# Two-layer attention trunk (MLA plus stick-breaking): group projection emitted in steps between heads, later output split, and a separate scratch tag for the heads

A Trainium2 kernel in Tile, reviewed for correctness before it was run.

## The reference

~~~python
import math
import jax, jax.numpy as jnp
from jax import lax
import numpy as np
D_MODEL = 1024
BATCH = 1
SEQ = 512
DEPTH = 2
N_A = DEPTH // 2
N_B = DEPTH - N_A
PLE_DIM = 256
N_HEADS = 16
HEAD_DIM = 64
ROPE_DIM = 32
QK_DIM = HEAD_DIM + ROPE_DIM
Q_LORA = 384
KV_LORA = 256
MIX_WIDTH = N_HEADS * HEAD_DIM
MLA_IN = Q_LORA + KV_LORA + ROPE_DIM + MIX_WIDTH
SB_IN = 2 * MIX_WIDTH
ROPE_THETA = 10000.0
Q_BLOCK = 128
EPS = 1e-6
kernel_name = "yoco_mla_stickbreaking_hybrid"
def rmsnorm(x, g):
    xf = x.astype(jnp.float32)
    y = xf * lax.rsqrt(jnp.mean(xf * xf, axis=-1, keepdims=True) + EPS)
    return (y * g.astype(jnp.float32)).astype(x.dtype)
def rope(x, pos):
    half = ROPE_DIM // 2
    inv = 1.0 / (ROPE_THETA ** (jnp.arange(half, dtype=jnp.float32) / half))
    ang = pos.astype(jnp.float32)[..., None] * inv
    cos = jnp.cos(ang)[:, :, None, :]
    sin = jnp.sin(ang)[:, :, None, :]
    x1 = x[..., :half].astype(jnp.float32)
    x2 = x[..., half:].astype(jnp.float32)
    out = jnp.concatenate([x1 * cos - x2 * sin, x2 * cos + x1 * sin], axis=-1)
    return out.astype(x.dtype)
def _blocks(q):
    B, H, S, d = q.shape
    nb = S // Q_BLOCK
    return q.reshape(B, H, nb, Q_BLOCK, d).transpose(2, 0, 1, 3, 4), nb
def _unblocks(o):
    nb, B, H, qb, d = o.shape
    return o.transpose(1, 2, 0, 3, 4).reshape(B, H, nb * qb, d)
def causal_softmax_attention(q, k, v):
    S = q.shape[2]
    qb, nb = _blocks(q)
    s_idx = jnp.arange(S)
    scale = QK_DIM ** -0.5
    def one(args):
        qi, bi = args
        t_idx = bi * Q_BLOCK + jnp.arange(Q_BLOCK)
        logits = jnp.einsum('bhqd,bhkd->bhqk', qi, k,
                            preferred_element_type=jnp.float32) * scale
        mask = s_idx[None, :] <= t_idx[:, None]
        w = jax.nn.softmax(jnp.where(mask, logits, -jnp.inf), axis=-1)
        return jnp.einsum('bhqk,bhkd->bhqd', w.astype(v.dtype), v)
    return _unblocks(lax.map(one, (qb, jnp.arange(nb))))
def stick_breaking_attention(q, k, v):
    S = q.shape[2]
    qb, nb = _blocks(q)
    s_idx = jnp.arange(S)
    scale = HEAD_DIM ** -0.5
    def one(args):
        qi, bi = args
        t_idx = bi * Q_BLOCK + jnp.arange(Q_BLOCK)
        z = jnp.einsum('bhqd,bhkd->bhqk', qi, k,
                       preferred_element_type=jnp.float32) * scale
        mask = s_idx[None, :] < t_idx[:, None]
        log_beta = jax.nn.log_sigmoid(z)
        log_one_minus = jnp.where(mask, jax.nn.log_sigmoid(-z), 0.0)
        tail = lax.cumsum(log_one_minus, axis=log_one_minus.ndim - 1,
                          reverse=True) - log_one_minus
        a = jnp.where(mask, jnp.exp(log_beta + tail), 0.0)
        return jnp.einsum('bhqk,bhkd->bhqd', a.astype(v.dtype), v)
    return _unblocks(lax.map(one, (qb, jnp.arange(nb))))
def mla_layer(x, positions, ln_g, w_in, q_norm_g, kv_norm_g, w_q_up, w_kv_up,
              q_head_g, k_head_g, w_out):
    B, S, _ = x.shape
    h = rmsnorm(x, ln_g)
    proj = h @ w_in
    c_q, c_kv, k_rope, gate = jnp.split(
        proj, [Q_LORA, Q_LORA + KV_LORA, Q_LORA + KV_LORA + ROPE_DIM], axis=-1)
    q = (rmsnorm(c_q, q_norm_g) @ w_q_up).reshape(B, S, N_HEADS, QK_DIM)
    kv = (rmsnorm(c_kv, kv_norm_g) @ w_kv_up).reshape(B, S, N_HEADS, 2 * HEAD_DIM)
    k_nope, v = kv[..., :HEAD_DIM], kv[..., HEAD_DIM:]
    k = jnp.concatenate(
        [k_nope, jnp.broadcast_to(k_rope[:, :, None, :], (B, S, N_HEADS, ROPE_DIM))], axis=-1)
    q = rmsnorm(q, q_head_g)
    k = rmsnorm(k, k_head_g)
    q = jnp.concatenate([q[..., :HEAD_DIM], rope(q[..., HEAD_DIM:], positions)], axis=-1)
    k = jnp.concatenate([k[..., :HEAD_DIM], rope(k[..., HEAD_DIM:], positions)], axis=-1)
    o = causal_softmax_attention(q.transpose(0, 2, 1, 3), k.transpose(0, 2, 1, 3),
                                 v.transpose(0, 2, 1, 3))
    o = o.transpose(0, 2, 1, 3).reshape(B, S, MIX_WIDTH) * jax.nn.silu(gate)
    return x + o @ w_out
def sb_layer(x, k_sh, v_sh, ln_g, w_in, w_out):
    B, S, _ = x.shape
    h = rmsnorm(x, ln_g)
    q, gate = jnp.split(h @ w_in, [MIX_WIDTH], axis=-1)
    q = q.reshape(B, S, N_HEADS, HEAD_DIM).transpose(0, 2, 1, 3)
    o = stick_breaking_attention(q, k_sh, v_sh)
    o = o.transpose(0, 2, 1, 3).reshape(B, S, MIX_WIDTH) * jax.nn.silu(gate)
    return x + o @ w_out
def setup_inputs(seed: int = 0) -> dict:
    key = jax.random.key(seed)
    ks = jax.random.split(key, 24)
    def w(k, shape, fan_in):
        return jax.random.normal(k, shape, jnp.float32) * (fan_in ** -0.5)
    def gain(k, shape):
        return 1.0 + 0.02 * jax.random.normal(k, shape, jnp.float32)
    x = jax.random.normal(ks[0], (BATCH, SEQ, D_MODEL), jnp.float32)
    p = jax.random.normal(ks[1], (DEPTH, BATCH, SEQ, PLE_DIM), jnp.float32)
    offs = jax.random.randint(ks[2], (BATCH, 1), 0, 1024, dtype=jnp.int32)
    positions = offs + jnp.arange(SEQ, dtype=jnp.int32)[None, :]
    return {
        "x": x,
        "p": p,
        "positions": positions,
        "mla_ln_g": gain(ks[3], (N_A, D_MODEL)),
        "mla_w_in": w(ks[4], (N_A, D_MODEL, MLA_IN), D_MODEL),
        "mla_q_norm_g": gain(ks[5], (N_A, Q_LORA)),
        "mla_kv_norm_g": gain(ks[6], (N_A, KV_LORA)),
        "mla_w_q_up": w(ks[7], (N_A, Q_LORA, N_HEADS * QK_DIM), Q_LORA),
        "mla_w_kv_up": w(ks[8], (N_A, KV_LORA, N_HEADS * 2 * HEAD_DIM), KV_LORA),
        "mla_q_head_g": gain(ks[9], (N_A, QK_DIM)),
        "mla_k_head_g": gain(ks[10], (N_A, QK_DIM)),
        "mla_w_out": w(ks[11], (N_A, MIX_WIDTH, D_MODEL), MIX_WIDTH),
        "kv_ln_g": gain(ks[12], (D_MODEL,)),
        "w_kv_shared": w(ks[13], (D_MODEL, 2 * MIX_WIDTH), D_MODEL),
        "sb_ln_g": gain(ks[14], (N_B, D_MODEL)),
        "sb_w_in": w(ks[15], (N_B, D_MODEL, SB_IN), D_MODEL),
        "sb_w_out": w(ks[16], (N_B, MIX_WIDTH, D_MODEL), MIX_WIDTH),
        "ple_w_proj": w(ks[17], (DEPTH, PLE_DIM, D_MODEL), PLE_DIM),
        "ple_w_gate": w(ks[18], (DEPTH, D_MODEL, D_MODEL), D_MODEL),
    }
def reference(x, p, positions, mla_ln_g, mla_w_in, mla_q_norm_g, mla_kv_norm_g,
              mla_w_q_up, mla_w_kv_up, mla_q_head_g, mla_k_head_g, mla_w_out,
              kv_ln_g, w_kv_shared, sb_ln_g, sb_w_in, sb_w_out,
              ple_w_proj, ple_w_gate):
    B, S, _ = x.shape
    k_sh = v_sh = None
    for i in range(DEPTH):
        if i < N_A:
            x = mla_layer(x, positions, mla_ln_g[i], mla_w_in[i], mla_q_norm_g[i],
                          mla_kv_norm_g[i], mla_w_q_up[i], mla_w_kv_up[i],
                          mla_q_head_g[i], mla_k_head_g[i], mla_w_out[i])
        else:
            j = i - N_A
            x = sb_layer(x, k_sh, v_sh, sb_ln_g[j], sb_w_in[j], sb_w_out[j])
        x = x + jax.nn.sigmoid(x @ ple_w_gate[i]) * (p[i] @ ple_w_proj[i])
        if i == N_A - 1:
            kv = rmsnorm(x, kv_ln_g) @ w_kv_shared
            k_sh = kv[..., :MIX_WIDTH].reshape(B, S, N_HEADS, HEAD_DIM).transpose(0, 2, 1, 3)
            v_sh = kv[..., MIX_WIDTH:].reshape(B, S, N_HEADS, HEAD_DIM).transpose(0, 2, 1, 3)
    return x
_drawn_inputs = setup_inputs
def setup_inputs(seed=0):
    import zlib
    import numpy as np
    out = dict(_drawn_inputs(seed))
    spreads = {}
    factors = {'mla_ln_g': 8.0,
     'mla_q_norm_g': 8.0,
     'mla_kv_norm_g': 8.0,
     'mla_q_head_g': 8.0,
     'mla_k_head_g': 8.0,
     'kv_ln_g': 8.0,
     'sb_ln_g': 8.0}
    for name, (base, spread) in spreads.items():
        noise = np.random.default_rng([zlib.crc32(name.encode()), seed]).standard_normal(out[name].shape)
        drawn = base * np.exp(spread * noise) if base else spread * noise
        out[name] = __import__('jax').numpy.asarray(drawn.astype(out[name].dtype))
    for name, factor in factors.items():
        out[name] = (out[name] * factor).astype(out[name].dtype)
    return out
~~~

## The kernel before

This version deadlocked:

~~~text
DeadlockException: Deadlock detected!
Tile s323_1747 (needed by I-1748, InstMatmult from kernel.py::74) is waiting for a slot of tag 's' of pool 'pp' (bufs=2); all of that tag's slots are held by s315_1716, s319_1731.
Tile wh422_2169 (needed by I-2171, InstTensorCopy from kernel.py::81) is waiting for a slot of tag 'wh' of pool 'sp' (bufs=2); all of that tag's slots are held by wh296_1630, wh406_2090.
Tile A298_1634 (needed by I-1646, InstTensorCopy from kernel.py::356) is waiting for a slot of tag 'A' of pool 'sp' (bufs=8); all of that tag's slots are held by A156_1016, A157_1017, A172_1095, A173_1096, A230_1351, A278_1546, A282_1555, A283_1556.
Tile g307_1676 (needed by I-1677, InstMatmult from kernel.py::74) is waiting for a slot of tag 'g' of pool 'pp' (bufs=3); all of that tag's slots are held by g301_1637, g303_1650, g305_1663.
Tile ws653_3112 (needed by I-3113, InstDMACopy from kernel.py::86) is waiting for a slot of tag 'ws' of pool 'sp' (bufs=3); all of that tag's slots are held by ws421_2167, ws634_3030, ws645_3072.
If the tiles on a line above must be live at the same time, raise bufs= for their tag or give some of them another tag.
  line 642, in kernel: with tile.TileContext(nc) as tc:
~~~

~~~python
import concourse.bass as bass
from concourse import mybir
from concourse.masks import make_identity
F32 = mybir.dt.float32
F32R = mybir.dt.float32r
BF16 = mybir.dt.bfloat16
I32 = mybir.dt.int32
AF = mybir.ActivationFunctionType
ALU = mybir.AluOpType
AX = mybir.AxisListType
PSUM = bass.MemoryType.PSUM
DRAM = bass.MemoryType.DRAM
P = 128
S = 512
D = 1024
NK = D // P
NT = S // P
NH = 16
HD = 64
RD = 32
QK = HD + RD
QL = 384
KL = 256
GH = 4
NG = NH // GH
EPS = 1e-6
NEG = -1.0e30
NCOL = 29
C_LN, C_QN, C_KVN, C_KVLN, C_SBLN = 0, 8, 11, 13, 21
INV_FREQ = [1.0, 0.5623413324356079, 0.3162277638912201, 0.17782793939113617, 0.10000000149011612,
            0.05623412877321243, 0.03162277862429619, 0.017782794311642647, 0.009999999776482582,
            0.005623413249850273, 0.003162277862429619, 0.0017782794311642647, 0.0010000000474974513,
            0.000562341301701963, 0.0003162277862429619, 0.00017782794020604342]
TWO_PI_PARTS = (6.283203125, -1.7821788787841797e-05, 4.0e-09)
PTC = 1664
def _two_pi_parts():
    import math
    rest = 2.0 * math.pi
    parts = []
    for _ in range(2):
        e = math.floor(math.log2(abs(rest)))
        q = 2.0 ** (e - 11)
        c = round(rest / q) * q
        parts.append(c)
        rest -= c
    parts.append(rest)
    return parts
def f32(ap):
    return ap.bitcast(F32)
def trunk_kernel(tc, A):
    from contextlib import ExitStack
    with ExitStack() as ctx:
        Trunk(ctx, tc, A).run()
class Trunk:
    def __init__(self, ctx, tc, A):
        self.tc, self.nc, self.A = tc, tc.nc, A
        self.cp = ctx.enter_context(tc.tile_pool(name="cp", bufs=1))
        self.sp = ctx.enter_context(tc.tile_pool(name="sp", bufs=1))
        self.pp = ctx.enter_context(tc.tile_pool(name="pp", bufs=1, space=PSUM))
        self.dp = ctx.enter_context(tc.tile_pool(name="dp", bufs=1, space=DRAM))
        self.n = 0
    BUFS = {"A": 8, "B": 10, "qk": 12, "gate": 8, "v": 2, "f": 11, "ws": 3, "wh": 2, "wl": 2, "R": 1,
            "sm": 16, "smg": 2, "g": 3, "s": 2, "t": 2, "o": 1}
    def t(self, shape, dt, tag):
        self.n += 1
        return self.sp.tile(shape, dt, tag=tag, name=f"{tag}{self.n}", bufs=self.BUFS[tag])
    def ps(self, shape, tag):
        self.n += 1
        return self.pp.tile(shape, F32, tag=tag, name=f"{tag}{self.n}", bufs=self.BUFS[tag])
    def const(self, shape, dt, name):
        return self.cp.tile(shape, dt, tag=name, name=name)
    def mm3(self, ps, wh, wl, xh, xl, first, last):
        mm = self.nc.tensor.matmul
        mm(ps, lhsT=wh, rhs=xl, start=first, stop=False)
        mm(ps, lhsT=wh, rhs=xh, start=False, stop=False)
        mm(ps, lhsT=wl, rhs=xh, start=False, stop=last)
    def split_w(self, src, shape, lo_engine=None):
        nc = self.nc
        wh = self.t(shape, F32R, "wh")
        wl = self.t(shape, F32R, "wl")
        nc.scalar.copy(out=wh, in_=src)
        (lo_engine or nc.gpsimd).tensor_tensor(out=wl, in0=src, in1=f32(wh), op=ALU.subtract)
        return wh, wl
    def load_w(self, src, shape):
        ws = self.t(shape, F32, "ws")
        self.nc.sync.dma_start(out=ws, in_=src)
        return ws
    def split_act(self, src, tag, scale=None, lo_engine=None):
        nc = self.nc
        if tag == "A":
            pair = self.t([P, 2, S], F32R, tag)
            hi, lo = pair[:, 0], pair[:, 1]
        else:
            hi, lo = [self.t([P, S], F32R, x) for x in ((tag, tag) if isinstance(tag, str) else tag)]
        if scale is None:
            nc.scalar.copy(out=hi, in_=src)
            (lo_engine or nc.vector).tensor_tensor(out=lo, in0=src, in1=f32(hi), op=ALU.subtract)
        else:
            nc.scalar.activation(hi, src, AF.Copy, scale=scale)
            nc.vector.scalar_tensor_tensor(out=lo, in0=src, scalar=scale, in1=f32(hi), op0=ALU.mult, op1=ALU.subtract)
        return hi, lo
    def gemm(self, w_dram, acts, evac, gain=None):
        for m in range(w_dram.shape[0]):
            self.gemm_chunk(w_dram[m], m, acts, evac, gain)
    def gemm_chunk(self, w_dram, m, acts, evac, gain=None):
        nc = self.nc
        nk = len(acts)
        ws = self.load_w(w_dram, [P, nk, P])
        lo_engine = None
        if gain is not None:
            nc.gpsimd.tensor_tensor(out=ws, in0=ws, in1=gain.unsqueeze(2).to_broadcast((P, nk, P)), op=ALU.mult)
            lo_engine = nc.vector
        wh, wl = self.split_w(ws, [P, nk, P], lo_engine)
        ps = self.ps([P, S], "g")
        for k in range(nk):
            xh, xl = acts[k]
            self.mm3(ps, wh[:, k], wl[:, k], xh, xl, k == 0, k == nk - 1)
        evac(m, ps)
    def row_rsqrt(self, sq):
        nc = self.nc
        ps = self.ps([P, S], "o")
        nc.tensor.matmul(ps, lhsT=self.ones, rhs=sq, start=True, stop=True)
        r = self.t([P, S], F32, "R")
        nc.vector.tensor_scalar(out=r, in0=ps, scalar1=1.0 / D, scalar2=EPS, op0=ALU.mult, op1=ALU.add)
        nc.gpsimd.tensor_tensor(out=r, in0=r, in1=self.mhalf.to_broadcast((P, S)), op=ALU.pow)
        return r
    def setup(self):
        nc, A = self.nc, self.A
        self.ident = self.const([P, P], F32, "ident")
        make_identity(nc, self.ident)
        self.identb = self.const([P, P], BF16, "identb")
        nc.vector.tensor_copy(out=self.identb, in_=self.ident)
        self.ones = self.const([P, P], F32, "ones")
        nc.vector.memset(self.ones, 1.0)
        self.mhalf = self.const([P, 1], F32, "mhalf")
        nc.vector.memset(self.mhalf, -0.5)
        self.mask = self.const([P, S], F32, "mask")
        nc.gpsimd.memset(self.mask, 0.0)
        nc.gpsimd.affine_select(out=self.mask[:, S - P:S], in_=self.mask[:, S - P:S], pattern=[[-1, P]],
                                compare_op=ALU.is_ge, fill=NEG, base=0, channel_multiplier=1)
        self.maskb = self.const([P, P], BF16, "maskb")
        nc.gpsimd.memset(self.maskb, 0.0)
        nc.gpsimd.affine_select(out=self.maskb, in_=self.maskb, pattern=[[-1, P]],
                                compare_op=ALU.is_ge, fill=NEG, base=-1, channel_multiplier=1)
        self.pt = []
        for i in range(2):
            pair = []
            for nm in "hl":
                t = self.const([P, PTC], F32R, f"pt{nm}{i}")
                nc.vector.memset(f32(t[:, 3 * 384 + 256:3 * 384 + 384]), 0.0)
                pair.append(t)
            self.pt.append(pair)
    def load_small(self):
        nc, A = self.nc, self.A
        self.hg = self.const([QK, 2], F32, "hg")
        nc.sync.dma_start(out=self.hg, in_=A["head_cols"])
        self.grow = self.const([P, 2 * RD], F32, "grow")
        nc.sync.dma_start(out=self.grow, in_=A["rope_gains"].to_broadcast((P, 2 * RD)))
        self.pos = self.const([P, NT], I32, "pos")
        nc.sync.dma_start(out=self.pos, in_=A["positions"])
    def rope_tables(self):
        nc = self.nc
        v = nc.vector
        H = RD // 2
        shp = [P, NT, H]
        inv = self.const([P, H], F32, "inv")
        for i, f in enumerate(INV_FREQ):
            nc.gpsimd.memset(inv[:, i:i + 1], f)
        posf = self.const([P, NT], F32, "posf")
        v.tensor_copy(out=posf, in_=self.pos)
        r = self.const(shp, F32, "ang")
        v.tensor_tensor(out=r, in0=posf.unsqueeze(2).to_broadcast(shp), in1=inv.unsqueeze(1).to_broadcast(shp),
                        op=ALU.mult)
        magic = 1.5 * 2.0 ** 23
        k = self.const(shp, F32, "turn")
        kh = self.const(shp, F32, "turnh")
        v.tensor_scalar(out=k, in0=r, scalar1=0.15915494309189535, scalar2=magic, op0=ALU.mult, op1=ALU.add)
        v.tensor_scalar(out=k, in0=k, scalar1=-magic, scalar2=None, op0=ALU.add)
        v.tensor_scalar(out=kh, in0=k, scalar1=1.0 / 2048, scalar2=magic, op0=ALU.mult, op1=ALU.add)
        v.tensor_scalar(out=kh, in0=kh, scalar1=-magic, scalar2=2048.0, op0=ALU.add, op1=ALU.mult)
        v.tensor_tensor(out=k, in0=k, in1=kh, op=ALU.subtract)
        for c in _two_pi_parts():
            for q in (kh, k):
                v.scalar_tensor_tensor(out=r, in0=q, scalar=-c, in1=r, op0=ALU.mult, op1=ALU.add)
        lim = 3.1415925
        v.tensor_scalar(out=r, in0=r, scalar1=lim, scalar2=-lim, op0=ALU.min, op1=ALU.max)
        cos, sin = k, kh
        nc.scalar.activation(sin, r, AF.Sin)
        v.scalar_tensor_tensor(out=r, in0=r, scalar=-1.0, in1=r, op0=ALU.mult, op1=ALU.max)
        v.tensor_scalar(out=r, in0=r, scalar1=-1.0, scalar2=1.5707963267948966, op0=ALU.mult, op1=ALU.add)
        nc.scalar.activation(cos, r, AF.Sin)
        self.tabs = []
        for i in range(2):
            ct = self.const([P, NT, RD], F32, f"ct{i}")
            st = self.const([P, NT, RD], F32, f"st{i}")
            g1 = self.grow[:, i * RD:i * RD + H].unsqueeze(1).to_broadcast(shp)
            g2 = self.grow[:, i * RD + H:(i + 1) * RD].unsqueeze(1).to_broadcast(shp)
            v.tensor_tensor(out=ct[:, :, 0:H], in0=cos, in1=g1, op=ALU.mult)
            v.tensor_tensor(out=ct[:, :, H:RD], in0=cos, in1=g2, op=ALU.mult)
            v.scalar_tensor_tensor(out=st[:, :, 0:H], in0=sin, scalar=-1.0, in1=g2, op0=ALU.mult, op1=ALU.mult)
            v.tensor_tensor(out=st[:, :, H:RD], in0=sin, in1=g1, op=ALU.mult)
            self.tabs.append((ct, st))
    def rope(self, out, x, ct, st):
        nc = self.nc
        H = RD // 2
        t1 = self.t(list(x.shape), F32, "f")
        if len(x.shape) == 4:
            ct, st = [a.unsqueeze(2).to_broadcast(x.shape) for a in (ct, st)]
        lo, hi = [(slice(None),) * (len(x.shape) - 1) + (q,) for q in (slice(0, H), slice(H, RD))]
        nc.gpsimd.tensor_tensor(out=t1[lo], in0=x[hi], in1=st[lo], op=ALU.mult)
        nc.gpsimd.tensor_tensor(out=t1[hi], in0=x[lo], in1=st[hi], op=ALU.mult)
        nc.gpsimd.tensor_tensor(out=out, in0=x, in1=ct, op=ALU.mult)
        nc.gpsimd.tensor_tensor(out=out, in0=out, in1=t1, op=ALU.add)
    def mla_in(self):
        nc, A = self.nc, self.A
        gc = self.const([P, NCOL], F32, "gc")
        self.gc = gc
        nc.sync.dma_start(out=gc, in_=A["gain_cols"])
        MC = (QL + KL) // P
        acc = [self.ps([P, S], "g") for _ in range(3)] + [self.ps([P, S], "s") for _ in range(2)]
        xacts = []
        sqx = self.t([P, S], F32, "f")
        for k in range(NK):
            xs = self.t([P, S], F32, "f")
            nc.sync.dma_start(out=xs, in_=A["xT"][k])
            ws = self.load_w(A["w_c"][k], [P, QL + KL])
            if k == 0:
                wr = self.const([P, NK, RD], F32, "wr")
                wrh = self.const([P, NK, RD], F32R, "wrh")
                wrl = self.const([P, NK, RD], F32R, "wrl")
            xh, xl = self.split_act(xs, "A", scale=gc[:, C_LN + k:C_LN + k + 1])
            xacts.append((xh, xl))
            wh, wl = self.split_w(ws, [P, QL + KL])
            for m in range(MC):
                self.mm3(acc[m], wh[:, m * P:(m + 1) * P], wl[:, m * P:(m + 1) * P], xh, xl, k == 0, k == NK - 1)
            if k == 0:
                nc.scalar.activation(sqx, xs, AF.Square)
            else:
                sq = self.t([P, S], F32, "f")
                nc.scalar.activation(sq, xs, AF.Square)
                nc.gpsimd.tensor_tensor(out=sqx, in0=sqx, in1=sq, op=ALU.add)
        self.xacts = xacts
        nc.sync.dma_start(out=wr, in_=A["w_r"])
        self.load_small()
        sqs = []
        lats = []
        for m in range(MC):
            lats.append(self.split_act(acc[m], "B", scale=gc[:, C_QN + m:C_QN + m + 1]))
            if m in (0, QL // P):
                sq = self.t([P, S], F32, "f")
                nc.scalar.activation(sq, acc[m], AF.Square)
                sqs.append(sq)
            else:
                s2 = self.t([P, S], F32, "f")
                nc.scalar.activation(s2, acc[m], AF.Square)
                nc.gpsimd.tensor_tensor(out=sqs[-1], in0=sqs[-1], in1=s2, op=ALU.add)
        self.cq, self.ckv = lats[:QL // P], lats[QL // P:]
        nc.scalar.copy(out=wrh, in_=wr)
        nc.vector.tensor_tensor(out=wrl, in0=wr, in1=f32(wrh), op=ALU.subtract)
        kps = self.ps([P, NT, RD], "t")
        for t in range(NT):
            ts = slice(t * P, (t + 1) * P)
            for k in range(NK):
                xh, xl = xacts[k]
                self.mm3(kps[:, t], xh[:, ts], xl[:, ts], wrh[:, k], wrl[:, k],
                         k == 0, k == NK - 1)
        sps = self.ps([P, 3, NT], "o")
        for i, sq in enumerate([sqx] + sqs):
            for t in range(NT):
                nc.tensor.matmul(sps[:, i, t:t + 1], lhsT=sq[:, t * P:(t + 1) * P], rhs=self.ones[:, 0:1],
                                 start=True, stop=True)
        st = self.const([P, 3, NT], F32, "stats")
        v = nc.vector
        v.tensor_copy(out=st, in_=sps)
        w = self.const([P, 8, NT], F32, "statw")
        vx, vq, vkv, exx, euq, t0, skv2, krc = [w[:, i] for i in range(8)]
        v.tensor_scalar(out=vx, in0=st[:, 0], scalar1=1.0 / D, scalar2=EPS, op0=ALU.mult, op1=ALU.add)
        v.tensor_scalar(out=exx, in0=vx, scalar1=EPS, scalar2=None, op0=ALU.mult)
        v.scalar_tensor_tensor(out=vq, in0=st[:, 1], scalar=1.0 / QL, in1=exx, op0=ALU.mult, op1=ALU.add)
        v.scalar_tensor_tensor(out=vkv, in0=st[:, 2], scalar=1.0 / KL, in1=exx, op0=ALU.mult, op1=ALU.add)
        v.tensor_scalar(out=euq, in0=vq, scalar1=EPS, scalar2=None, op0=ALU.mult)
        self.euq = euq
        sx = self.const([P, 2, NT], F32, "sxkv")
        nc.gpsimd.tensor_tensor(out=sx[:, 0], in0=vx, in1=self.mhalf.to_broadcast((P, NT)), op=ALU.pow)
        nc.gpsimd.tensor_tensor(out=sx[:, 1], in0=vkv, in1=self.mhalf.to_broadcast((P, NT)), op=ALU.pow)
        self.sx, self.skv = sx[:, 0], sx[:, 1]
        v.scalar_tensor_tensor(out=skv2, in0=self.skv, scalar=1.0 / QK, in1=self.skv, op0=ALU.mult, op1=ALU.mult)
        self.skv2 = skv2
        kr = self.const([P, NT, RD], F32, "kr")
        v.tensor_copy(out=kr, in_=kps)
        ksq = self.t([P, NT, RD], F32, "f")
        v.tensor_tensor(out=ksq, in0=kr, in1=kr, op=ALU.mult)
        v.tensor_reduce(t0, ksq, axis=AX.X, op=ALU.add)
        v.tensor_tensor(out=krc, in0=self.sx, in1=self.sx, op=ALU.mult)
        v.scalar_tensor_tensor(out=krc, in0=krc, scalar=1.0 / QK, in1=t0, op0=ALU.mult, op1=ALU.mult)
        v.tensor_scalar(out=krc, in0=krc, scalar1=EPS, scalar2=None, op0=ALU.add)
        self.krc = krc
        self.R1 = self.row_rsqrt(sqx)
        self.rope_tables()
        self.krot = self.const([P, NT, RD], F32, "krot")
        self.rope(self.krot, kr, *self.tabs[1])
        hs = self.const([QK, 1], F32, "hs")
        nc.vector.memset(hs, QK ** -0.5)
        nc.vector.scalar_tensor_tensor(out=hs[0:HD], in0=self.hg[0:HD, 0:1], scalar=QK ** -0.5,
                                       in1=self.hg[0:HD, 1:2], op0=ALU.mult, op1=ALU.mult)
        self.hs = hs
    def gate_evac(self, R):
        nc = self.nc
        def evac(m, ps):
            g = self.t([P, S], F32, "gate")
            nc.vector.tensor_tensor(out=g, in0=ps, in1=R, op=ALU.mult)
            sg = self.t([P, S], F32, "f")
            nc.scalar.activation(sg, g, AF.Sigmoid)
            nc.gpsimd.tensor_tensor(out=g, in0=g, in1=sg, op=ALU.mult)
            self.gates[m] = g
        return evac
    def mla_group(self, g):
        nc, A, v = self.nc, self.A, self.nc.vector
        wq = self.load_w(A["w_q"][g], [P, 3, GH * QK])
        wqh, wql = self.split_w(wq, [P, 3, GH * QK])
        qn = [self.t([P, 2, GH, QK], F32, "A") for _ in range(2)]
        sm = self.t([P, 8, NT * GH], F32, "smg")
        ssq, uq, rq, ssk, uk, rk, fa, fb = [sm[:, i] for i in range(8)]
        for t in range(NT):
            ts = slice(t * P, (t + 1) * P)
            ps = self.ps([P, GH * QK], "g")
            for k in range(3):
                ch, cl = self.cq[k]
                self.mm3(ps, ch[:, ts], cl[:, ts], wqh[:, k], wql[:, k], k == 0, k == 2)
            sq = self.t([P, GH, QK], F32, "f")
            nc.scalar.activation(sq, ps, AF.Square)
            nc.scalar.copy(out=qn[t // 2][:, t % 2], in_=ps)
            v.tensor_reduce(ssq[:, t * GH:(t + 1) * GH], sq, axis=AX.X, op=ALU.add)
        b4 = lambda a: a.unsqueeze(2).to_broadcast((P, NT, GH))
        r4 = lambda a: a.rearrange("p (t h) -> p t h", t=NT)
        v.scalar_tensor_tensor(out=r4(uq), in0=r4(ssq), scalar=1.0 / QK, in1=b4(self.euq), op0=ALU.mult, op1=ALU.add)
        nc.gpsimd.tensor_tensor(out=rq, in0=uq, in1=self.mhalf.to_broadcast((P, NT * GH)), op=ALU.pow)
        for i, q in enumerate(qn):
            qa = q.rearrange("p t h d -> p (t h) d")
            n = 2 * GH
            v.tensor_tensor(out=qa, in0=qa, in1=rq[:, i * n:(i + 1) * n].unsqueeze(2).to_broadcast((P, n, QK)),
                            op=ALU.mult)
            self.rope(q[:, :, :, HD:QK], q[:, :, :, HD:QK], *[x[:, 2 * i:2 * i + 2] for x in self.tabs[0]])
        wk = self.load_w(A["w_kv"][g], [P, 2, 2 * GH * HD])
        wkh, wkl = self.split_w(wk, [P, 2, 2 * GH * HD])
        kn = [self.t([P, 2, GH, QK], F32, "A") for _ in range(2)]
        V = self.t([P, NT, GH, 2 * HD], F32R, "v")
        for t in range(NT):
            ts = slice(t * P, (t + 1) * P)
            ps = self.ps([P, 2, GH, HD], "g")
            for k in range(2):
                ch, cl = self.ckv[k]
                self.mm3(ps, ch[:, ts], cl[:, ts], wkh[:, k], wkl[:, k], k == 0, k == 1)
            sq = self.t([P, GH, HD], F32, "f")
            nc.scalar.activation(sq, ps[:, 0], AF.Square)
            nc.scalar.copy(out=kn[t // 2][:, t % 2, :, 0:HD], in_=ps[:, 0])
            v.tensor_reduce(ssk[:, t * GH:(t + 1) * GH], sq, axis=AX.X, op=ALU.add)
            self.v_evac(V[:, t], ps[:, 1], self.skv[:, t:t + 1])
        v.tensor_tensor(out=r4(uk), in0=r4(ssk), in1=b4(self.skv2), op=ALU.mult)
        v.tensor_tensor(out=r4(uk), in0=r4(uk), in1=b4(self.krc), op=ALU.add)
        nc.gpsimd.tensor_tensor(out=rk, in0=uk, in1=self.mhalf.to_broadcast((P, NT * GH)), op=ALU.pow)
        v.tensor_tensor(out=r4(fa), in0=r4(rk), in1=b4(self.skv), op=ALU.mult)
        v.tensor_tensor(out=r4(fb), in0=r4(rk), in1=b4(self.sx), op=ALU.mult)
        for i, k in enumerate(kn):
            ka = k.rearrange("p t h d -> p (t h) d")
            n = 2 * GH
            v.tensor_tensor(out=ka[:, :, 0:HD], in0=ka[:, :, 0:HD],
                            in1=fa[:, i * n:(i + 1) * n].unsqueeze(2).to_broadcast((P, n, HD)), op=ALU.mult)
            v.tensor_tensor(out=k[:, :, :, HD:QK],
                            in0=self.krot[:, 2 * i:2 * i + 2].unsqueeze(2).to_broadcast((P, 2, GH, RD)),
                            in1=r4(fb)[:, 2 * i:2 * i + 2].unsqueeze(3).to_broadcast((P, 2, GH, RD)), op=ALU.mult)
        return qn, kn, V
    def v_evac(self, V, ps, scale):
        nc = self.nc
        hi, lo, src = V[:, :, 0:HD], V[:, :, HD:2 * HD], ps
        nc.scalar.activation(hi, src, AF.Copy, scale=scale)
        nc.vector.scalar_tensor_tensor(out=lo, in0=src, scalar=scale, in1=f32(hi), op0=ALU.mult, op1=ALU.subtract)
    def head_t(self, src, hh, scale):
        nc = self.nc
        ps = self.ps([QK, S], "t")
        for t in range(NT):
            nc.tensor.transpose(ps[:, t * P:(t + 1) * P], src[t // 2][:, t % 2, hh], self.ident)
        hi = self.t([QK, S], F32R, "qk")
        lo = self.t([QK, S], F32R, "qk")
        if scale is None:
            nc.scalar.copy(out=hi, in_=ps)
            nc.vector.tensor_tensor(out=lo, in0=ps, in1=f32(hi), op=ALU.subtract)
        else:
            nc.scalar.activation(hi, ps, AF.Copy, scale=scale)
            nc.vector.scalar_tensor_tensor(out=lo, in0=ps, scalar=scale, in1=f32(hi), op0=ALU.mult, op1=ALU.subtract)
        return hi, lo
    def pt_evac(self, j, e, n, pt):
        nc = self.nc
        ps = self.ps([P, j + 1, P], "t")
        for c in range(j + 1):
            nc.tensor.transpose(ps[:, c], e[:, c * P:(c + 1) * P], self.ident)
        views = [bass.AP(x.tensor, x[:, j * P:(j + 1) * P].offset, [list(x.ap[0]), [384, j + 1], [1, P]]) for x in pt]
        nc.scalar.copy(out=views[0], in_=ps)
        nc.vector.tensor_tensor(out=views[1], in0=ps, in1=f32(views[0]), op=ALU.subtract)
    def av(self, h, V, pt):
        nc = self.nc
        hh = h % GH
        ps = self.ps([P, S], "o")
        for c in range(NT):
            q0 = min(c, NT - 2) * P
            for i, x in enumerate(pt):
                nc.tensor.matmul(ps[:, q0:S], lhsT=V[:, c, hh], rhs=x[:, c * 384 + q0:c * 384 + S],
                                 start=(c == 0 and i == 0), stop=(c == NT - 1 and i == 1))
        main, rest = (slice(0, HD), slice(HD, P)) if h % 2 == 0 else (slice(HD, P), slice(0, HD))
        if h % 2 == 0:
            self.opair = self.t([P, S], F32, "f")
        tmp = self.opair
        nc.scalar.copy(out=tmp[main], in_=ps[rest])
        nc.vector.tensor_tensor(out=tmp[main], in0=ps[main], in1=tmp[main], op=ALU.add)
        if h % 2 == 1:
            g = self.gates[h // 2]
            nc.gpsimd.tensor_tensor(out=g, in0=g, in1=tmp, op=ALU.mult)
            self.og[h // 2] = self.split_act(g, "A")
    def mla_head(self, h, qn, kn, V):
        nc, v = self.nc, self.nc.vector
        hh = h % GH
        qh, ql = self.head_t(qn, hh, self.hs)
        kh, kl = self.head_t(kn, hh, None)
        pt = self.pt[h % 2]
        for j in range(NT):
            n = (j + 1) * P
            nn = max(n, 2 * P)
            js = slice(j * P, n)
            ps = self.ps([P, S], "s")
            self.mm3(ps[:, 0:nn], qh[:, js], ql[:, js], kh[:, 0:nn], kl[:, 0:nn], True, True)
            e = self.t([P, S], F32, "f")
            st = self.t([P, 4], F32, "sm")
            v.tensor_tensor_reduce(out=e[:, 0:n], in0=ps[:, 0:n], in1=self.mask[:, S - n:S], scale=1.0, scalar=-3.0e38,
                                   op0=ALU.add, op1=ALU.max, accum_out=st[:, 0:1])
            v.tensor_scalar(out=st[:, 1:2], in0=st[:, 0:1], scalar1=-1.0, scalar2=None, op0=ALU.mult)
            nc.scalar.activation(e[:, 0:n], e[:, 0:n], AF.Exp, bias=st[:, 1:2], accum_out=st[:, 2:3])
            v.reciprocal(out=st[:, 3:4], in_=st[:, 2:3])
            nc.gpsimd.tensor_scalar(out=e[:, 0:n], in0=e[:, 0:n], scalar1=st[:, 3:4], scalar2=1.0,
                                    op0=ALU.mult, op1=ALU.mult)
            self.pt_evac(j, e, n, pt)
        self.av(h, V, pt)
    def sb_group(self, g):
        nc, A, v = self.nc, self.A, self.nc.vector
        ks, qs = {}, {}
        def k_evac(m, ps):
            kr = self.t([P, S], F32, "f")
            v.tensor_tensor(out=kr, in0=ps, in1=self.R2, op=ALU.mult)
            a = self.t([P, S], F32R, "B")
            b = self.t([P, S], F32R, "B")
            lo, hi = slice(0, HD), slice(HD, P)
            nc.scalar.copy(out=a[lo], in_=kr[lo])
            nc.scalar.copy(out=b[hi], in_=kr[hi])
            v.tensor_tensor(out=a[hi], in0=kr[lo], in1=f32(a[lo]), op=ALU.subtract)
            v.tensor_tensor(out=b[lo], in0=kr[hi], in1=f32(b[hi]), op=ALU.subtract)
            ks[2 * m], ks[2 * m + 1] = a, b
        def q_evac(m, ps):
            qr = self.t([P, S], F32, "f")
            v.tensor_tensor(out=qr, in0=ps, in1=self.R2, op=ALU.mult)
            for i, own in enumerate((slice(0, HD), slice(HD, P))):
                oth = slice(HD, P) if i == 0 else slice(0, HD)
                a = self.t([P, S], F32R, "qk")
                b = self.t([P, S], F32R, "qk")
                nc.scalar.copy(out=a[own], in_=qr[own])
                nc.scalar.copy(out=a[oth], in_=qr[own])
                v.tensor_tensor(out=b[own], in0=qr[own], in1=f32(a[own]), op=ALU.subtract)
                v.tensor_tensor(out=b[oth], in0=qr[own], in1=f32(a[own]), op=ALU.subtract)
                qs[2 * m + i] = (a, b)
        gkv = self.gc[:, C_KVLN:C_KVLN + NK]
        gsb = self.gc[:, C_SBLN:C_SBLN + NK]
        for m in (2 * g, 2 * g + 1):
            self.gemm_chunk(A["w_k"][m], m, self.x2, k_evac, gkv)
        for m in (2 * g, 2 * g + 1):
            self.gemm_chunk(A["w_sq"][m], m, self.x2, q_evac, gsb)
        V = self.t([P, NT, GH, 2 * HD], F32R, "v")
        halves = []
        for i in range(2):
            src = self.load_w(A["w_v"][g, i], [P, NK // 2, GH * HD])
            gk = self.gc[:, C_KVLN + i * 4:C_KVLN + i * 4 + 4].unsqueeze(2).to_broadcast((P, 4, GH * HD))
            nc.gpsimd.tensor_tensor(out=src, in0=src, in1=gk, op=ALU.mult)
            halves.append(self.split_w(src, [P, 4, GH * HD], nc.vector))
        for t in range(NT):
            ts = slice(t * P, (t + 1) * P)
            ps = self.ps([P, GH, HD], "g")
            for k in range(NK):
                xh, xl = self.x2[k]
                wh, wl = halves[k // 4]
                self.mm3(ps, xh[:, ts], xl[:, ts], wh[:, k % 4], wl[:, k % 4], k == 0, k == NK - 1)
            self.v_evac(V[:, t], ps, self.r2[:, t:t + 1])
        for m in (2 * g, 2 * g + 1):
            self.gemm_chunk(A["w_sg"][m], m, self.x2, self.gate_evac(self.R2), gsb)
        return qs, ks, V
    def sb_head(self, h, qs, ks, V):
        nc, v = self.nc, self.nc.vector
        k = ks[h]
        qa, qb = qs[h]
        pt = self.pt[h % 2]
        for j in range(NT):
            n = (j + 1) * P
            nn = max(n, 2 * P)
            js = slice(j * P, n)
            ps = self.ps([P, S], "s")
            nc.tensor.matmul(ps[:, 0:nn], lhsT=qa[:, js], rhs=k[:, 0:nn], start=True, stop=False)
            nc.tensor.matmul(ps[:, 0:nn], lhsT=qb[:, js], rhs=k[:, 0:nn], start=False, stop=False)
            nc.tensor.matmul(ps[:, js], lhsT=self.identb, rhs=self.maskb, start=False, stop=True)
            om = self.t([P, S + 8], F32, "f")
            b = self.t([P, S + 8], F32, "f")
            nc.vector.memset(om[:, n:n + 1], 1.0)
            nc.scalar.activation(om[:, 0:n], ps[:, 0:n], AF.Sigmoid, scale=-(HD ** -0.5))
            nc.scalar.activation(b[:, 0:n], ps[:, 0:n], AF.Sigmoid, scale=HD ** -0.5)
            v.tensor_tensor_scan(out=om[:, 0:n][:, ::-1], data0=om[:, 0:n][:, ::-1], data1=om[:, 0:n][:, ::-1],
                                 initial=1.0, op0=ALU.mult, op1=ALU.bypass)
            nc.gpsimd.tensor_tensor(out=b[:, 0:n], in0=b[:, 0:n], in1=om[:, 1:n + 1], op=ALU.mult)
            self.pt_evac(j, b, n, pt)
        self.av(h, V, pt)
    def pp_gemm(self, i):
        nc, A = self.nc, self.A
        pacts = []
        for k in range(2):
            ps = self.t([P, S], F32, "f")
            nc.sync.dma_start(out=ps, in_=A["pT"][i, k])
            pacts.append(self.split_act(ps, "B"))
        self.ppt = [None] * NK
        big = self.t([P, NK // 2, S], F32, "v")
        for half in range(2):
            wh, wl = self.split_w(self.load_w(A["w_pp"][i, half], [P, 4, 2, P]), [P, 4, 2, P])
            for mc in range(4):
                ps = self.ps([P, S], "g")
                for k in range(2):
                    xh, xl = pacts[k]
                    self.mm3(ps, wh[:, mc, k], wl[:, mc, k], xh, xl, k == 0, k == 1)
                o = self.t([P, S], F32, "B") if half == 0 else big[:, mc]
                nc.scalar.copy(out=o, in_=ps)
                self.ppt[half * 4 + mc] = o
    def out_ple(self, i, w_out, resid, w_gate, finish):
        nc, A, v = self.nc, self.A, self.nc.vector
        x1 = [None] * NK
        def evac(m, ps):
            xs = self.t([P, S], F32, "f")
            nc.sync.dma_start(out=xs, in_=resid[m])
            v.tensor_tensor(out=xs, in0=ps, in1=xs, op=ALU.add)
            x1[m] = self.split_act(xs, "qk" if m < 6 else "B")
        self.gemm(w_out, self.og, evac)
        def evac2(m, ps):
            g = self.t([P, S], F32, "f")
            nc.scalar.activation(g, ps, AF.Sigmoid)
            nc.gpsimd.tensor_tensor(out=g, in0=g, in1=self.ppt[m], op=ALU.mult)
            v.tensor_tensor(out=g, in0=g, in1=f32(x1[m][0]), op=ALU.add)
            v.tensor_tensor(out=g, in0=g, in1=f32(x1[m][1]), op=ALU.add)
            finish(m, g)
        self.gemm(w_gate, x1, evac2)
    def run(self):
        nc, A, v = self.nc, self.A, self.nc.vector
        self.setup()
        self.mla_in()
        self.gates = [None] * NK
        self.og = [None] * NK
        self.gemm(A["w_g"], self.xacts, self.gate_evac(self.R1))
        grp = self.mla_group(0)
        for g in range(NG):
            nxt = self.mla_group(g + 1) if g + 1 < NG else None
            for hh in range(GH):
                self.mla_head(g * GH + hh, *grp)
            grp = nxt
        self.pp_gemm(0)
        x2d = self.dp.tile([NK, P, S], F32, tag="x2d", name="x2d")
        self.x2 = [None] * NK
        sqx = self.t([P, S], F32, "f")
        def fin0(m, x):
            nc.sync.dma_start(out=x2d[m], in_=x)
            self.x2[m] = self.split_act(x, "A")
            if m == 0:
                nc.scalar.activation(sqx, x, AF.Square)
            else:
                sq = self.t([P, S], F32, "f")
                nc.scalar.activation(sq, x, AF.Square)
                nc.gpsimd.tensor_tensor(out=sqx, in0=sqx, in1=sq, op=ALU.add)
        self.out_ple(0, A["w_o"][0], A["xT"], A["w_pg"][0], fin0)
        self.R2 = self.row_rsqrt(sqx)
        sps = self.ps([P, NT], "o")
        for t in range(NT):
            nc.tensor.matmul(sps[:, t:t + 1], lhsT=sqx[:, t * P:(t + 1) * P], rhs=self.ones[:, 0:1],
                             start=True, stop=True)
        r2 = self.const([P, NT], F32, "r2")
        v.tensor_scalar(out=r2, in0=sps, scalar1=1.0 / D, scalar2=EPS, op0=ALU.mult, op1=ALU.add)
        nc.gpsimd.tensor_tensor(out=r2, in0=r2, in1=self.mhalf.to_broadcast((P, NT)), op=ALU.pow)
        self.r2 = r2
        self.gates = [None] * NK
        self.og = [None] * NK
        grp = self.sb_group(0)
        for g in range(NG):
            nxt = self.sb_group(g + 1) if g + 1 < NG else None
            for hh in range(GH):
                self.sb_head(g * GH + hh, *grp)
            grp = nxt
        self.pp_gemm(1)
        def fin1(m, x):
            nc.sync.dma_start(out=A["out"][m], in_=x)
        self.out_ple(1, A["w_o"][1], x2d, A["w_pg"][1], fin1)
def pack(inp):
    import numpy as np
    f = {k: np.asarray(v) for k, v in inp.items()}
    c = np.ascontiguousarray
    def wst(w):
        k, m = w.shape
        return c(w.reshape(k // P, P, m // P, P).transpose(2, 1, 0, 3))
    def cols(g):
        return g.reshape(-1, P).T
    o = {}
    o["xT"] = c(f["x"][0].T).reshape(NK, P, S)
    o["pT"] = c(f["p"][:, 0].transpose(0, 2, 1)).reshape(2, 2, P, S)
    o["positions"] = c(f["positions"][0].reshape(NT, P).T)
    o["gain_cols"] = c(np.concatenate([cols(f["mla_ln_g"][0]), cols(f["mla_q_norm_g"][0]), cols(f["mla_kv_norm_g"][0]),
                                       cols(f["kv_ln_g"]), cols(f["sb_ln_g"][0])], axis=1))
    o["head_cols"] = c(np.stack([f["mla_q_head_g"][0], f["mla_k_head_g"][0]], axis=1))
    o["rope_gains"] = c(np.concatenate([f["mla_q_head_g"][0][HD:], f["mla_k_head_g"][0][HD:]])[None])
    w = f["mla_w_in"][0]
    o["w_c"] = c(w[:, :QL + KL]).reshape(NK, P, QL + KL)
    o["w_r"] = c(w[:, QL + KL:QL + KL + RD].reshape(NK, P, RD).transpose(1, 0, 2))
    o["w_g"] = wst(w[:, QL + KL + RD:])
    o["w_q"] = c(f["mla_w_q_up"][0].reshape(3, P, NG, GH * QK).transpose(2, 1, 0, 3))
    kv = f["mla_w_kv_up"][0].reshape(2, P, NG, GH, 2, HD).transpose(2, 1, 0, 4, 3, 5)
    o["w_kv"] = c(kv).reshape(NG, P, 2, 2 * GH * HD)
    o["w_o"] = np.stack([wst(f["mla_w_out"][0]), wst(f["sb_w_out"][0])])
    o["w_pg"] = np.stack([wst(f["ple_w_gate"][i]) for i in range(2)])
    o["w_pp"] = np.stack([c(f["ple_w_proj"][i].reshape(2, P, 2, 4, P).transpose(2, 1, 3, 0, 4)) for i in range(2)])
    o["w_k"] = wst(f["w_kv_shared"][:, :D])
    o["w_v"] = c(f["w_kv_shared"][:, D:].reshape(2, 4, P, NG, GH * HD).transpose(3, 0, 2, 1, 4))
    o["w_sq"] = wst(f["sb_w_in"][0][:, :D])
    o["w_sg"] = wst(f["sb_w_in"][0][:, D:])
    return o
def kernel(**inputs):
    import numpy as np
    import concourse.bacc as bacc
    import concourse.tile as tile
    from concourse.bass_utils import run_bass_kernel_spmd
    arrays = pack(inputs)
    nc = bacc.Bacc("TRN2", target_bir_lowering=False, num_devices=1)
    A = {}
    for n, a in arrays.items():
        A[n] = nc.dram_tensor(f"in_{n}", a.shape, mybir.dt.from_np(a.dtype), kind="ExternalInput").ap()
    A["out"] = nc.dram_tensor("out", [NK, P, S], F32, kind="ExternalOutput").ap()
    with tile.TileContext(nc) as tc:
        trunk_kernel(tc, A)
    r = run_bass_kernel_spmd(nc, [{f"in_{n}": a for n, a in arrays.items()}], core_ids=[0])
    out = r.results[0]["out"]
    return np.ascontiguousarray(out.reshape(D, S).T)[None]
~~~

## The change

The change aims to remove the slot deadlock while still overlapping the projections of head group g+1 with the heads of group g. The group builders become generators that a new `layer` driver advances by a fixed number of steps after each head. Head scratch moves to its own tag `e`, so it no longer queues behind projection scratch. The hi/lo split of the gated outputs moves to the end of the layer, so it does not compete for `A` slots with the live q/k tiles or the second layer's `x2`.

~~~diff
--- before.py
+++ after.py
@@ -58,9 +58,9 @@
         self.sp = ctx.enter_context(tc.tile_pool(name="sp", bufs=1))
         self.pp = ctx.enter_context(tc.tile_pool(name="pp", bufs=1, space=PSUM))
         self.dp = ctx.enter_context(tc.tile_pool(name="dp", bufs=1, space=DRAM))
         self.n = 0
-    BUFS = {"A": 8, "B": 10, "qk": 12, "gate": 8, "v": 2, "f": 11, "ws": 3, "wh": 2, "wl": 2, "R": 1,
+    BUFS = {"A": 8, "B": 10, "qk": 12, "gate": 8, "v": 2, "f": 7, "e": 4, "ws": 3, "wh": 2, "wl": 2, "R": 1,
             "sm": 16, "smg": 2, "g": 3, "s": 2, "t": 2, "o": 1}
     def t(self, shape, dt, tag):
         self.n += 1
         return self.sp.tile(shape, dt, tag=tag, name=f"{tag}{self.n}", bufs=self.BUFS[tag])
@@ -313,9 +313,9 @@
             nc.scalar.activation(sg, g, AF.Sigmoid)
             nc.gpsimd.tensor_tensor(out=g, in0=g, in1=sg, op=ALU.mult)
             self.gates[m] = g
         return evac
-    def mla_group(self, g):
+    def mla_group(self, g, res):
         nc, A, v = self.nc, self.A, self.nc.vector
         wq = self.load_w(A["w_q"][g], [P, 3, GH * QK])
         wqh, wql = self.split_w(wq, [P, 3, GH * QK])
         qn = [self.t([P, 2, GH, QK], F32, "A") for _ in range(2)]
@@ -330,8 +330,10 @@
             sq = self.t([P, GH, QK], F32, "f")
             nc.scalar.activation(sq, ps, AF.Square)
             nc.scalar.copy(out=qn[t // 2][:, t % 2], in_=ps)
             v.tensor_reduce(ssq[:, t * GH:(t + 1) * GH], sq, axis=AX.X, op=ALU.add)
+            if t == 1:
+                yield
         b4 = lambda a: a.unsqueeze(2).to_broadcast((P, NT, GH))
         r4 = lambda a: a.rearrange("p (t h) -> p t h", t=NT)
         v.scalar_tensor_tensor(out=r4(uq), in0=r4(ssq), scalar=1.0 / QK, in1=b4(self.euq), op0=ALU.mult, op1=ALU.add)
         nc.gpsimd.tensor_tensor(out=rq, in0=uq, in1=self.mhalf.to_broadcast((P, NT * GH)), op=ALU.pow)
@@ -340,8 +342,9 @@
             n = 2 * GH
             v.tensor_tensor(out=qa, in0=qa, in1=rq[:, i * n:(i + 1) * n].unsqueeze(2).to_broadcast((P, n, QK)),
                             op=ALU.mult)
             self.rope(q[:, :, :, HD:QK], q[:, :, :, HD:QK], *[x[:, 2 * i:2 * i + 2] for x in self.tabs[0]])
+        yield
         wk = self.load_w(A["w_kv"][g], [P, 2, 2 * GH * HD])
         wkh, wkl = self.split_w(wk, [P, 2, 2 * GH * HD])
         kn = [self.t([P, 2, GH, QK], F32, "A") for _ in range(2)]
         V = self.t([P, NT, GH, 2 * HD], F32R, "v")
@@ -355,8 +358,10 @@
             nc.scalar.activation(sq, ps[:, 0], AF.Square)
             nc.scalar.copy(out=kn[t // 2][:, t % 2, :, 0:HD], in_=ps[:, 0])
             v.tensor_reduce(ssk[:, t * GH:(t + 1) * GH], sq, axis=AX.X, op=ALU.add)
             self.v_evac(V[:, t], ps[:, 1], self.skv[:, t:t + 1])
+            if t == 1:
+                yield
         v.tensor_tensor(out=r4(uk), in0=r4(ssk), in1=b4(self.skv2), op=ALU.mult)
         v.tensor_tensor(out=r4(uk), in0=r4(uk), in1=b4(self.krc), op=ALU.add)
         nc.gpsimd.tensor_tensor(out=rk, in0=uk, in1=self.mhalf.to_broadcast((P, NT * GH)), op=ALU.pow)
         v.tensor_tensor(out=r4(fa), in0=r4(rk), in1=b4(self.skv), op=ALU.mult)
@@ -368,9 +373,9 @@
                             in1=fa[:, i * n:(i + 1) * n].unsqueeze(2).to_broadcast((P, n, HD)), op=ALU.mult)
             v.tensor_tensor(out=k[:, :, :, HD:QK],
                             in0=self.krot[:, 2 * i:2 * i + 2].unsqueeze(2).to_broadcast((P, 2, GH, RD)),
                             in1=r4(fb)[:, 2 * i:2 * i + 2].unsqueeze(3).to_broadcast((P, 2, GH, RD)), op=ALU.mult)
-        return qn, kn, V
+        res[:] = [qn, kn, V]
     def v_evac(self, V, ps, scale):
         nc = self.nc
         hi, lo, src = V[:, :, 0:HD], V[:, :, HD:2 * HD], ps
         nc.scalar.activation(hi, src, AF.Copy, scale=scale)
@@ -414,9 +419,8 @@
         nc.vector.tensor_tensor(out=tmp[main], in0=ps[main], in1=tmp[main], op=ALU.add)
         if h % 2 == 1:
             g = self.gates[h // 2]
             nc.gpsimd.tensor_tensor(out=g, in0=g, in1=tmp, op=ALU.mult)
-            self.og[h // 2] = self.split_act(g, "A")
     def mla_head(self, h, qn, kn, V):
         nc, v = self.nc, self.nc.vector
         hh = h % GH
         qh, ql = self.head_t(qn, hh, self.hs)
@@ -427,9 +431,9 @@
             nn = max(n, 2 * P)
             js = slice(j * P, n)
             ps = self.ps([P, S], "s")
             self.mm3(ps[:, 0:nn], qh[:, js], ql[:, js], kh[:, 0:nn], kl[:, 0:nn], True, True)
-            e = self.t([P, S], F32, "f")
+            e = self.t([P, S], F32, "e")
             st = self.t([P, 4], F32, "sm")
             v.tensor_tensor_reduce(out=e[:, 0:n], in0=ps[:, 0:n], in1=self.mask[:, S - n:S], scale=1.0, scalar=-3.0e38,
                                    op0=ALU.add, op1=ALU.max, accum_out=st[:, 0:1])
             v.tensor_scalar(out=st[:, 1:2], in0=st[:, 0:1], scalar1=-1.0, scalar2=None, op0=ALU.mult)
@@ -438,9 +442,9 @@
             nc.gpsimd.tensor_scalar(out=e[:, 0:n], in0=e[:, 0:n], scalar1=st[:, 3:4], scalar2=1.0,
                                     op0=ALU.mult, op1=ALU.mult)
             self.pt_evac(j, e, n, pt)
         self.av(h, V, pt)
-    def sb_group(self, g):
+    def sb_group(self, g, res):
         nc, A, v = self.nc, self.A, self.nc.vector
         ks, qs = {}, {}
         def k_evac(m, ps):
             kr = self.t([P, S], F32, "f")
@@ -468,10 +472,12 @@
         gkv = self.gc[:, C_KVLN:C_KVLN + NK]
         gsb = self.gc[:, C_SBLN:C_SBLN + NK]
         for m in (2 * g, 2 * g + 1):
             self.gemm_chunk(A["w_k"][m], m, self.x2, k_evac, gkv)
+            yield
         for m in (2 * g, 2 * g + 1):
             self.gemm_chunk(A["w_sq"][m], m, self.x2, q_evac, gsb)
+            yield
         V = self.t([P, NT, GH, 2 * HD], F32R, "v")
         halves = []
         for i in range(2):
             src = self.load_w(A["w_v"][g, i], [P, NK // 2, GH * HD])
@@ -485,11 +491,14 @@
                 xh, xl = self.x2[k]
                 wh, wl = halves[k // 4]
                 self.mm3(ps, xh[:, ts], xl[:, ts], wh[:, k % 4], wl[:, k % 4], k == 0, k == NK - 1)
             self.v_evac(V[:, t], ps, self.r2[:, t:t + 1])
+            if t == 1:
+                yield
         for m in (2 * g, 2 * g + 1):
+            yield
             self.gemm_chunk(A["w_sg"][m], m, self.x2, self.gate_evac(self.R2), gsb)
-        return qs, ks, V
+        res[:] = [qs, ks, V]
     def sb_head(self, h, qs, ks, V):
         nc, v = self.nc, self.nc.vector
         k = ks[h]
         qa, qb = qs[h]
@@ -501,10 +510,10 @@
             ps = self.ps([P, S], "s")
             nc.tensor.matmul(ps[:, 0:nn], lhsT=qa[:, js], rhs=k[:, 0:nn], start=True, stop=False)
             nc.tensor.matmul(ps[:, 0:nn], lhsT=qb[:, js], rhs=k[:, 0:nn], start=False, stop=False)
             nc.tensor.matmul(ps[:, js], lhsT=self.identb, rhs=self.maskb, start=False, stop=True)
-            om = self.t([P, S + 8], F32, "f")
-            b = self.t([P, S + 8], F32, "f")
+            om = self.t([P, S + 8], F32, "e")
+            b = self.t([P, S + 8], F32, "e")
             nc.vector.memset(om[:, n:n + 1], 1.0)
             nc.scalar.activation(om[:, 0:n], ps[:, 0:n], AF.Sigmoid, scale=-(HD ** -0.5))
             nc.scalar.activation(b[:, 0:n], ps[:, 0:n], AF.Sigmoid, scale=HD ** -0.5)
             v.tensor_tensor_scan(out=om[:, 0:n][:, ::-1], data0=om[:, 0:n][:, ::-1], data1=om[:, 0:n][:, ::-1],
@@ -547,21 +556,33 @@
             v.tensor_tensor(out=g, in0=g, in1=f32(x1[m][0]), op=ALU.add)
             v.tensor_tensor(out=g, in0=g, in1=f32(x1[m][1]), op=ALU.add)
             finish(m, g)
         self.gemm(w_gate, x1, evac2)
+    def layer(self, group, units, head):
+        res, nxt = [], []
+        for _ in group(0, res):
+            pass
+        for g in range(NG):
+            gen = group(g + 1, nxt) if g + 1 < NG else iter(())
+            done = 0
+            for hh in range(GH):
+                head(g * GH + hh, *res)
+                while done * GH < units * (hh + 1):
+                    next(gen, None)
+                    done += 1
+            for _ in gen:
+                pass
+            res, nxt = nxt, []
+        for i in range(NK):
+            self.og[i] = self.split_act(self.gates[i], "A")
     def run(self):
         nc, A, v = self.nc, self.A, self.nc.vector
         self.setup()
         self.mla_in()
         self.gates = [None] * NK
         self.og = [None] * NK
         self.gemm(A["w_g"], self.xacts, self.gate_evac(self.R1))
-        grp = self.mla_group(0)
-        for g in range(NG):
-            nxt = self.mla_group(g + 1) if g + 1 < NG else None
-            for hh in range(GH):
-                self.mla_head(g * GH + hh, *grp)
-            grp = nxt
+        self.layer(self.mla_group, 4, self.mla_head)
         self.pp_gemm(0)
         x2d = self.dp.tile([NK, P, S], F32, tag="x2d", name="x2d")
         self.x2 = [None] * NK
         sqx = self.t([P, S], F32, "f")
@@ -585,14 +606,9 @@
         nc.gpsimd.tensor_tensor(out=r2, in0=r2, in1=self.mhalf.to_broadcast((P, NT)), op=ALU.pow)
         self.r2 = r2
         self.gates = [None] * NK
         self.og = [None] * NK
-        grp = self.sb_group(0)
-        for g in range(NG):
-            nxt = self.sb_group(g + 1) if g + 1 < NG else None
-            for hh in range(GH):
-                self.sb_head(g * GH + hh, *grp)
-            grp = nxt
+        self.layer(self.sb_group, 8, self.sb_head)
         self.pp_gemm(1)
         def fin1(m, x):
             nc.sync.dma_start(out=A["out"][m], in_=x)
         self.out_ple(1, A["w_o"][1], x2d, A["w_pg"][1], fin1)
~~~

## The check

The check is the build for the chip, then a run in the instruction-level simulator with its race detector on. The run must end, and the outputs must be finite and agree with the reference within bounds. The ways it can end:

A. it passes
B. a data race: two accesses to the same memory (SBUF, PSUM or DRAM) that nothing orders, a PSUM bank conflict among them
C. a semaphore race: a wait that different increments can meet, or an increment or clear that is not ordered with a wait and can change what the wait sees
D. deadlock or hang: instructions wait on each other for ever, whether the build finds the cycle, the simulator stops, or the run times out
E. NaN or inf turns up in an output or on the way
F. wrong values: finite, but they differ from the reference by more than the check allows
G. a read of memory that was never written or still holds another tile's data, or an access out of bounds
H. the build refuses the kernel: no space, an operand or instruction that the hardware rules do not allow, or a check of the builder such as low-precision accumulation
I. the chip stops the program with an error

## The review, before the run

**Slots (highest risk).** Tiles of one tag take slots in code order. If every tag fits when the code is walked in order, the earliest unscheduled instruction can always proceed. So each tag is counted in that order.

- `A` (8): `xacts` takes 8 and is dead after the `w_g` gemm. Each MLA group needs `qn` 2 + `kn` 2, and two groups make 8. The old ninth claim, `self.og[h // 2] = self.split_act(g, "A")` inside `av`, is gone. The eight `og` tiles come after the last head. `fin0` splits `x2` into `A` only after the `w_out` gemm has consumed `og`. `x2` then holds all 8 until `sb_group(3)` ends, and nothing else asks for `A` before the second `og`.
- `qk` (12): an MLA head takes 4. `x1` takes 12 with all heads finished. `sb_group` takes 8 per group, so two whole groups would need 16. This is the place that deserves the least trust.
  - With `units` = 8, `while done * GH < units * (hh + 1)` gives two steps per head.
  - After head 0 come both k chunks; after head 1 come both q chunks.
  - By then heads 0 and 1 are done, so 4 + 8 = 12, an exact fit. The later groups repeat it.
- `B` (10): latents 10, dead before `pp_gemm`; then `pacts` 4 + `ppt` 4; then `ppt` 4 + `x1` 4; two SB groups of keys 8.
- `v` (2): current and next group. `big` is alone.
- `gate` (8): the first layer's tiles die at the `og` split, before the second layer's gates.
- `f` (7): the peak is about 5 in `mla_in`. Later there is `opair`, held across two heads, plus one or two evacuation tiles.
- `e` (4): one per MLA row block, two per SB block.
- `wh`/`wl` (2): both SB `halves` are live across the `t == 1` yield. Steps 5 and 6 follow head 2 together, and heads take none.
- `R`, `smg`, `sm`, `ws`: safe.

PSUM is 3+2+2+1 = 8 banks, and no yield falls while a PSUM tile is open.

**Generators.** `mla_group` has 3 yields and 4 segments; `sb_group` has 7 yields and 8 segments. `next(gen, None)` absorbs the end. `res[:] = ...` fills the list object passed in, and `res, nxt = nxt, []` makes a fresh one. Each group is complete before its first head, and SB gates `2g, 2g+1` exist before those heads read them. `self.opair` is touched only in `av`.

**SBUF.** `f` shrinks from 11×2080 to 7×2048 bytes and `e` adds 4×2080, slightly less in total. My total is near 207,000 bytes per partition. The Trainium skill's SBUF page leaves about 208 KiB.

**Unwritten reads.** The `pt` ranges are 0–512, 512–896, 1024–1280 and 1408–1664. Columns 1408–1536 are the memset zeros; `pt_evac` writes the rest. `om[:, n:n+1]` is set to 1 before `om[:, 1:n+1]` is read. In `kn`, both nope and rope columns are written before the transposes.

**Ordering.** `pt` alternates by `h % 2`, and its hand-built views keep the same tensor, so the write-after-read against `av` of head h−2 stays tracked. PSUM pairs of two engines are serialised per bank within a tile. GpSimd operands are all SBUF. DVE pairs of SBUF inputs share a start partition, for example `kr[lo]` with `a[lo]`.

**PSUM accumulation.** The bf16 mask matmul adds to columns already written in its group. On a chip, columns left with `stop=False` are harmless, since the PSUM page of the Trainium skill says `last_mm` has no observable effect.

**Numerics.** Deferred norms carry eps correctly (`exx`, `euq`, `krc`). Head gains sit in `hs` and the rope tables. Logits have a spread near 64, but the hi/lo products keep close to fp32 accuracy. Masked scores of −1e30 give exp 0, sigmoid 0 and 1, with no NaN. The product scan reproduces the exclusive tail, and underflow agrees with the reference's zero.

Chances: A 0.77, B 0.02, C 0.01, D 0.07, E 0.02, F 0.05, G 0.02, H 0.03, I 0.01.

Forecast: A

## The result

The version passed the check.

## Why

**What the earlier run decides.** The before-version stopped in the build, and its tool lines can be placed by counting names, since `self.n` rises by one per `t` or `ps` call.

- Counted through the old code, A156, A157, A172 and A173 are group 1's `qn` and `kn`. A230 and A278 are `og[0]` and `og[1]`, split inside `av`. A282 and A283 are group 2's `qn`.
- The waiter, A298, is group 2's first `kn` tile. In code order it stands before heads 4–7, the last readers of group 1's four tiles, and before `out_ple`, the reader of `og`. Demand there was 4 + 2 + 4 = 10 against 8.
- Heads 4–7 could not simply run early. Head 4's first `e` was f316, behind f308 in the shared tag `f`. f308 is the Square of g307. g307 waited for g301, g303 and g305, whose copies into `kn` waited for A298. So s315 and s319 stayed full and s323 waited.

The change cuts this in two places. `self.og[i] = self.split_act(self.gates[i], "A")` now runs after the last head, which leaves 4 + 4 = 8. Head scratch has its own tag, so head scores no longer queue behind group squares.

**Why no other tag closes a loop.** Tiles of one tag are first written in code order, so a walk in that order that never exceeds a tag's slots always leaves a next instruction that can get its slots.

- `qk` (12) fits exactly in the second layer, and the fit depends on the pacing of the steps. `while done * GH < units * (hh + 1)` with `units` 8 runs two steps per head: two k chunks after head 0, two q chunks after head 1. Heads 2 and 3 then hold 4, the new group takes 8, and 4 + 8 = 12. Both q chunks one head earlier would make 6 + 8 = 14 in code order (not run).
- `A` in the second layer: `x2` holds all 8 until the last group's gate chunks, and `og` is claimed after them. With the split left in `av`, a ninth claim would come before the later groups' reads of `x2` (not run).
- `B` holds at most 8 keys of 10, `v` two groups of 2, and `wh`/`wl` the two `halves`; heads claim no weight tiles.
- PSUM is 3 + 2 + 2 + 1 = 8 banks.

**Results between generator and driver.** `res[:] = [qs, ks, V]` fills the list that was passed in. `for _ in gen: pass` finishes it before `res, nxt = nxt, []`. Each group is therefore complete, gates included, before `head(g * GH + hh, *res)` uses it. Rebinding with `res = [...]` would leave the caller's list empty and the head call short of arguments (not run).

**Data.** The reused `pt` tiles alternate by `h % 2`. The only columns read without being written per head, 1408–1536, get zeros in `setup`. `om[:, n:n+1]` is set to 1 before the shifted read. The delayed split reads `gates`, which `av` finished in place with `op=ALU.mult`, so the values are the same as before.

**What is not settled.** The `og` move, the `e` tag and the interleaving arrived together, so no run shows which are needed. The before-version never reached the simulator, so this is the first numeric evidence, and no error size is shown.

## On a chip

The pass covers the build, ordering and values in the simulator; nothing shown is a chip run or a timing. The ScalarE page of the Trainium skill describes Exp as a table of cubics that measures up to 165 ULP off; nothing shown measures Exp, Sigmoid or Sin on silicon. Nothing shown measures the chip's rounding of the F32R hi/lo products or the accuracy of the GpSimd `pow`.

## The review in hindsight

The forecast was right. The deciding step was the rule "If every tag fits when the code is walked in order, the earliest unscheduled instruction can always proceed", followed by a count for each tag. It picked out the exact fit in `qk` and worked out which heads are finished when the q chunks arrive, which is where running both q chunks a head earlier would have exceeded the slots.

One explanation was incomplete. "The old ninth claim" is right in code order: at `og[0]`, in head 1, groups 0 and 1 still own eight `A` tiles. The reported wait came later, where the old code wanted ten, two of them `og`; A230 is among the holders and no group 0 tile is, so heads 2 and 3 had already read group 0's tiles. The review did not trace how tag `f` tied head 4 to group 2's squares, which is why the heads could not run early. That is the role of the new tag `e`, which the review only counted. The verdict does not depend on it. The SBUF total of about 207,000 bytes was stated without its sum; the build's success shows that the tiles fit.

## What to carry to other kernels

When producers and consumers of two groups are interleaved, walk the code in order and count each tag's live tiles at every claim of a new tile, inside the steps as well as at their boundaries, including results that live until the end of the layer. Long-lived results that share a tag with short-lived operands use up the slots that the next group needs, as the two `og` tiles did. A scratch tag shared by both sides also fixes the order of their first writes, so a blocked producer can hold back a consumer that would have freed the slots.
